# A change to a kernel

A Trainium2 kernel in raw Bass. Each change is traced through the code before it is run; then its result is given, and at the end why.

## The inputs

From the reference program:

~~~python
D_MODEL = 1024
BATCH = 1
SEQ = 1024
DEPTH = 1
DEC_BATCH = 8
DEC_SEQ = 1
PAST_LEN = 8192
PAGE_SIZE = 128
H_RET = 8
DK_RET = 64
DV_RET = 64
RET_WIDTH = H_RET * DV_RET
RET_CHUNK = 128
RET_ROPE_BASE = 10000.0
H_ATT = 8
HD_ATT = 64
ATT_WIDTH = H_ATT * HD_ATT
ATT_ROPE_THETA = 500000.0
ROT_DIMS = HD_ATT // 4
DILATIONS = ((128, 1), (512, 4), (2048, 16))
WINDOW_MAX = 2048
Q_BLOCK = 128
MIX_WIDTH = RET_WIDTH + ATT_WIDTH
PROJ_WIDTH = 4 * RET_WIDTH + 3 * ATT_WIDTH
PROJ_SPLITS = (RET_WIDTH, 2 * RET_WIDTH, 3 * RET_WIDTH, 4 * RET_WIDTH,
               4 * RET_WIDTH + ATT_WIDTH, 4 * RET_WIDTH + 2 * ATT_WIDTH)
D_FF = 2816
CONV_W = 3
PLE_DIM = 256
LN_EPS = 1e-5
ALPHA = (2 * DEPTH) ** 0.25
BETA = (8 * DEPTH) ** -0.25
kernel_name = "hymba_retnet_dilated_convffn_step"
_drawn_inputs = setup_inputs
def setup_inputs(seed: int = 0) -> dict:
    key = jax.random.key(seed)
    ks = jax.random.split(key, 22)
    f32 = jnp.float32
    win_buf = min(WINDOW_MAX, PAST_LEN)
    two_f = 2 * D_FF
    def nrm(k, shape, scale):
        return jax.random.normal(k, shape, f32) * scale
    return {
        'x_prompt': nrm(ks[0], (BATCH, SEQ, D_MODEL), 1.0),
        'x_sample': nrm(ks[1], (DEC_BATCH, DEC_SEQ, D_MODEL), 1.0),
        'cache_k_win': nrm(ks[2], (DEPTH, DEC_BATCH, win_buf, H_ATT, HD_ATT), 1.0),
        'cache_v_win': nrm(ks[3], (DEPTH, DEC_BATCH, win_buf, H_ATT, HD_ATT), 1.0),
        'state_ret': nrm(ks[4], (DEPTH, DEC_BATCH, H_RET, DK_RET, DV_RET), 0.5),
        'state_conv': nrm(ks[5], (DEPTH, DEC_BATCH, CONV_W - 1, two_f), 1.0),
        'p_prompt': nrm(ks[6], (DEPTH, BATCH, SEQ, PLE_DIM), 1.0),
        'p_sample': nrm(ks[7], (DEPTH, DEC_BATCH, DEC_SEQ, PLE_DIM), 1.0),
        'ln_in_g': 1.0 + nrm(ks[8], (D_MODEL,), 0.02),
        'ln_in_b': nrm(ks[9], (D_MODEL,), 0.02),
        'w_in': nrm(ks[10], (DEPTH, D_MODEL, PROJ_WIDTH), D_MODEL ** -0.5),
        'w_out': nrm(ks[11], (DEPTH, MIX_WIDTH, D_MODEL), BETA * MIX_WIDTH ** -0.5),
        'ln1_g': 1.0 + nrm(ks[12], (DEPTH, D_MODEL), 0.02),
        'ln1_b': nrm(ks[13], (DEPTH, D_MODEL), 0.02),
        'w_up': nrm(ks[14], (DEPTH, D_MODEL, two_f), D_MODEL ** -0.5),
        'conv_w': nrm(ks[15], (DEPTH, CONV_W, two_f), CONV_W ** -0.5),
        'conv_b': nrm(ks[16], (DEPTH, two_f), 0.02),
        'w_down': nrm(ks[17], (DEPTH, D_FF, D_MODEL), BETA * D_FF ** -0.5),
        'w_ple_gate': nrm(ks[18], (DEPTH, D_MODEL, D_MODEL), D_MODEL ** -0.5),
        'w_ple_proj': nrm(ks[19], (DEPTH, PLE_DIM, D_MODEL), BETA * PLE_DIM ** -0.5),
        'ln2_g': 1.0 + nrm(ks[20], (DEPTH, D_MODEL), 0.02),
        'ln2_b': nrm(ks[21], (DEPTH, D_MODEL), 0.02),
    }
def setup_inputs(seed=0):
    import zlib
    import numpy as np
    out = dict(_drawn_inputs(seed))
    spreads = {}
    factors = {'ln1_g': 2.824, 'ln1_b': 2.692, 'conv_b': 6.469, 'ln2_g': 2.943, 'ln2_b': 2.748}
    for name, (base, spread) in spreads.items():
        noise = np.random.default_rng([zlib.crc32(name.encode()), seed]).standard_normal(out[name].shape)
        drawn = base * np.exp(spread * noise) if base else spread * noise
        out[name] = __import__('jax').numpy.asarray(drawn.astype(out[name].dtype))
    for name, factor in factors.items():
        out[name] = (out[name] * factor).astype(out[name].dtype)
    return out
~~~

## The kernel

This version passes the check below. Parts that the changes do not touch are left out, as marked.

~~~python
from contextlib import ExitStack
import numpy as np
import concourse.bass as bass
from concourse import mybir
F32 = mybir.dt.float32
F16 = mybir.dt.float16
ALU = mybir.AluOpType
ACT = mybir.ActivationFunctionType
AX_X = mybir.AxisListType.X
ds = bass.ds
P = 128
D = 1024
SEQ = 1024
NB = 8
NT = SEQ // P
KD = D // P
H = 8
E = 64
HP = H // 2
# ... lines 20 to 24 left out
PLE = 256
EPS = 1e-5
ALPHA = 2.0 ** 0.25
S_ACT = 16.0
S_W = 64.0
UNSCALE = 1.0 / (S_ACT * S_W)
ATT_SCALE = E ** -0.5
NEG = -1e30
BASE = 4
PASSES = ((0, 0), (0, 1), (1, 0))
def build(nc, x_prompt, x_sample, cache_k, cache_v, state_ret, state_conv, p_prompt, p_sample,
# ... lines 36 to 40 left out
    with outer:
        stage = ["all"]
        def sb(stack, name, shape, dt=F32):
            return stack.enter_context(nc.sbuf_tensor(f"{stage[0]}_{name}", shape, dt))
        own, before = [], []
        def sems(names):
            made = [nc.alloc_semaphore(name=f"{stage[0]}_{n}") for n in names.split()]
            own.extend(made)
            return made
# ... lines 50 to 71 left out
        PS = outer.enter_context(nc.psum_tensor("PS", [P, 8, 512], F32))
# ... lines 73 to 75 left out
        IDENT = sb(outer, "IDENT", [P, P])
        EPSC = sb(outer, "EPSC", [P, 2])
        MTS = sb(outer, "MTS", [P, 2, KD, NB], F16)
        CW = sb(outer, "CW", [P, 4, 2 * NCH])
# ... lines 80 to 84 left out
        MT = sb(mid, "MT", [P, 2, KD, SEQ], F16)
# ... lines 86 to 90 left out
        ROPE = sb(tables, "R_ROPE", [P, NT + 1, 2, E // 2])
# ... lines 92 to 95 left out
        with ExitStack() as st:
# ... lines 97 to 113 left out
            with nc.Block() as block:
# ... lines 115 to 149 left out
                def _(dve):
# ... lines 151 to 167 left out
                    def low(t, n, b):
                        dve.wait_ge(hi_ready, BASE + t + 1)
                        nc.vector.scalar_tensor_tensor(
                            HT[:, 1, :, ds(t * P, n)], PS[:, b:b + 2].rearrange("p b (k n) -> p (b k) n", k=4)[:, :, :n],
                            S_ACT, HT[:, 0, :, ds(t * P, n)], ALU.mult, ALU.subtract).then_inc(lo_ready, 1)
# ... lines 173 to 202 left out
                def _(pool):
# ... lines 204 to 206 left out
                    def scale(t, u, n):
# ... lines 208 to 225 left out
                def _(pe):
                    pe.wait_ge(const_in, BASE + 48)
                    def turn(t, u, n):
                        pe.wait_ge(h_ready, BASE + t + 1)
                        for k in range(KD):
                            last = nc.tensor.transpose(PS[:, 2 * u + k // 4, (k % 4) * P:(k % 4) * P + n],
                                                       HS[:n, u, k * P:(k + 1) * P], IDENT[:n, :n])
                        last.then_inc(turned, 1)
# ... lines 234 to 248 left out
                def _(act):
# ... lines 250 to 256 left out
                    def split(c):
                        act.wait_ge(w_in_s[c % 2], BASE + 32 * (c // 2) + 32)
                        nc.scalar.activation(WS[:, 0, 0, 2 * c:2 * c + 2], STG[:, c % 2], ACT.Copy,
                                             scale=S_W).then_inc(whi, 1)
# ... lines 261 to 277 left out
        with ExitStack() as st:
            STATE = sb(st, "STATE", [P, HP, P])
            T1 = sb(st, "T1", [P, 256])
            T2 = sb(st, "T2", [P, 256])
            QK = sb(st, "QK", [P, 2, 256])
            QKT = sb(st, "QKT", [P, 2, 256])
# ... lines 284 to 295 left out
            TB, SB, OB, UB, RB = PS[:, 2, 0:256], PS[:, 3:5, 0:P], PS[:, 7, 0:P], PS[:, 7, P:2 * P], PS[:, 6, 0:P]
            def Z(s):
# ... lines 298 to 327 left out
            with nc.Block() as block:
# ... lines 329 to 410 left out
                def _(act):
                    def body(act, p, kind):
                        cols = 384 if kind == "last" else 512
                        for s in range(nsteps(kind)):
                            if kind != "after":
# ... lines 416 to 422 left out
                                else:
                                    act.wait_ge(zs_out, BASE + 16 * p)
                                    nc.scalar.activation(ZS[:NB, 256:384], Z(s)[:NB, 256:384], ACT.Copy, scale=UNSCALE)
                                    nc.scalar.activation(ZS[:NB, 384:512], Z(s)[:NB, 384:512], ACT.Silu,
                                                         scale=UNSCALE).then_inc(v_ready, 1)
                            q, t = tile_at(s, 1, p, kind)
                            if t is not None:
# ... lines 430 to 432 left out
                                nc.scalar.activation(QKT[:, t % 2], TB, ACT.Copy).then_inc(qkt_ready, 1)
                            q, t = tile_at(s, 4, p, kind)
                            if t is not None:
                                act.wait_ge(r_turned, BASE + 8 * q + t + 1)
                                nc.scalar.activation(MT[:, 0, q, t * P:(t + 1) * P], RB, ACT.Copy, scale=S_ACT).then_inc(rhi, 1)
                            if s in (1, 3, 5, 7) and kind != "after":
                                c = s // 2
                                act.wait_ge(w_in_s[c % 2], BASE + 64 * p + 32 * (c // 2) + 32)
                                if c == 0:
                                    act.wait_ge(z_ready, BASE + 9 * p)
                                nc.scalar.activation(WS[:, (p + 1) % 2, 0, 2 * c:2 * c + 2, 0:cols], STG[:, c % 2, :, 0:cols],
                                                     ACT.Copy, scale=S_W).then_inc(whi, 1)
                    staggered(body)(act)
                @block.vector
                def _(dve):
                    nc.vector.memset(STATE[:], 0.0).then_inc(state_zero, 1)
                    dve.wait_ge(state_zero, BASE + 1)
                    def turn_pairs(p, s, n, out):
                        dve.wait_ge(z_ready, BASE + 9 * p + s + 1)
                        dve.wait_ge(rotated, BASE + 18 * p + 2 * s)
                        z = Z(s)[:n, 0:256].rearrange("p (g e) -> p g e", e=E // 2)
                        for j, dst in ((0, T1), (1, T2)):
                            nc.vector.tensor_tensor(dst[:n].rearrange("p (g e) -> p g e", e=E // 2), z,
                                                    ROPE[:n, s, j].unsqueeze(1).broadcast_to([n, 8, E // 2]),
                                                    ALU.mult).then_inc(halves, 1)
                        dve.wait_ge(halves, BASE + 18 * p + 2 * s + 2)
                        c, d, o = (x[:n].rearrange("p (g a e) -> p g a e", a=2, e=E // 2) for x in (T1, T2, out))
                        nc.vector.tensor_tensor(o[:, :, 0], c[:, :, 0], d[:, :, 1], ALU.subtract).then_inc(rotated, 1)
                        nc.vector.tensor_tensor(o[:, :, 1], c[:, :, 1], d[:, :, 0], ALU.add).then_inc(rotated, 1)
                    def body(dve, p, kind):
                        cols = 384 if kind == "last" else 512
                        for s in range(nsteps(kind)):
# ... lines 465 to 473 left out
                            if t is not None:
                                dve.wait_ge(out_ready, BASE + 8 * q + t - 3)
                                dve.wait_ge(qkt_ready, BASE + 8 * q + t + 1)
                                dve.wait_ge(rotated, BASE + 18 * q + 2 * t + 2)
                                nc.vector.tensor_tensor(QG[:, t % 4], QKT[:, t % 2, 0:P], GQ[:, q, :], ALU.mult).then_inc(qg_ready, 1)
# ... lines 479 to 481 left out
                            if t is not None:
                                dve.wait_ge(scored, BASE + 8 * q + t + 1)
# ... lines 484 to 487 left out
                            if t is not None:
                                dve.wait_ge(out_ready, BASE + 8 * q + t + 1)
                                for h in range(2):
                                    r = slice(h * E, (h + 1) * E)
                                    mm = nc.vector.scalar_tensor_tensor(STATE[r, q, h * E:(h + 1) * E], STATE[r, q, h * E:(h + 1) * E],
                                                                        GCH[r, q:q + 1] if isinstance(q, int) else GCH[r, ds(q, 1)],
                                                                        UB[r, h * E:(h + 1) * E], ALU.mult, ALU.add)
                                mm.then_inc(state_ready, 1)
                                for h in range(2):
                                    nc.vector.bn_stats(BST[:, h], OB[:, h * E:(h + 1) * E]).then_inc(stats, 1)
# ... lines 498 to 502 left out
                                nc.vector.tensor_scalar(VE[:], MV[:, :, 1], EPS, None, ALU.add).then_inc(var_ready, 1)
                            qu, u = tile_at(s, 4, p, kind)
                            if u is not None:
                                dve.wait_ge(rhi, BASE + 8 * qu + u + 1)
                                nc.vector.scalar_tensor_tensor(MT[:, 1, qu, u * P:(u + 1) * P], RB, S_ACT,
                                                               MT[:, 0, qu, u * P:(u + 1) * P], ALU.mult, ALU.subtract).then_inc(rlo, 1)
                            if s in (1, 3, 5, 7) and kind != "after":
                                c = s // 2
                                dve.wait_ge(whi, BASE + 4 * p + c + 1)
                                nc.vector.scalar_tensor_tensor(WS[:, (p + 1) % 2, 1, 2 * c:2 * c + 2, 0:cols], STG[:, c % 2, :, 0:cols],
                                                               S_W, WS[:, (p + 1) % 2, 0, 2 * c:2 * c + 2, 0:cols],
                                                               ALU.mult, ALU.subtract).then_inc(w_free, 1)
                            if t is not None:
                                dve.wait_ge(rstd_ready, BASE + 8 * q + t + 1)
                                for h in range(2):
                                    nc.vector.tensor_scalar(RN[:, h * E:(h + 1) * E], OB[:, h * E:(h + 1) * E], MV[:, h, 0:1],
                                                            RSTD[:, h:h + 1], ALU.subtract, ALU.mult).then_inc(normed, 1)
# ... lines 520 to 524 left out
                def _(pool):
                    count_from_base(pool)
                    with pool.Fori(0, HP * NT) as n:
# ... lines 528 to 531 left out
        stage[0] = "attention"
        with ExitStack() as st:
            NG = HP * (NT + 1)
            NA = HP * NT
            LS, LP = 2, 5
            S_P = 1024.0
            ROPE = sb(st, "ROPE", [P, NT + 1, 2, E // 8])
# ... lines 539 to 556 stand in the diff
                p, q = divmod(g, NT + 1)
                return (NT * p + q, p, q) if 0 <= g < NG and q < NT else (None, None, None)
            def reach(g, lag):
                i, p, q = tile_of(g - LS - 1)
                if i is not None:
# ... lines 562 to 575 stand in the diff
                if g >= NG:
                    return [(4 * (HP - 1) + k, HP - 1, k) for k in (4 + 2 * (g - NG), 5 + 2 * (g - NG)) if k < KD]
                if p == HP - 1:
                    return [(4 * p + s - 4, p, s - 4)] if 4 <= s < NT else []
                return [(4 * p + s // 2, p, s // 2)] if s in (1, 3, 5, 7) else []
            def weights(p, c):
                if p == HP - 1:
                    return WS[:, c // 4, :, 2 * (c % 4):2 * (c % 4) + 2], STG[:, c % 2]
                return WS[:, (p + 1) % 2, :, 2 * c:2 * c + 2, 0:384], STG[:, c % 2, :, 0:384]
            with nc.Block() as block:
                @block.sync
                def _(sp):
                    sp.sem_inc(w_free, 2)
                    for dst, src in ((ROPE, c_rope_att), (MASK, c_mask)):
                        sp.dma_start(dst[:], src).then_inc(tab_in, 16)
                    def load_w(p, c):
                        sp.wait_ge(w_free, BASE + 4 * p + c + 1)
                        if p == HP - 1:
                            sp.dma_start(STG[:, c % 2], w_out[0, c * P:(c + 1) * P].rearrange("p (c n) -> p c n", c=2)).then_inc(w_in_s[c % 2], 16)
                            return
# ... lines 596 to 609 stand in the diff
                        p, s = divmod(g, NT + 1)
                        sp.wait_ge(rotated, BASE + 2 * g + 2)
                        for j, pr, sm in ((1, kwin_p, kwin_s), (2, vwin_p, vwin_s)):
# ... lines 613 to 625 stand in the diff
                            sp.wait_ge(p_lo, BASE + x + 1)
                            if i >= 2:
                                sp.wait_ge(o_ready, BASE + i - 1)
                            sp.dma_start_transpose(PRT[:, x % 4, 0:2 * (q + 1)],
# ... lines 630 to 636 stand in the diff
                                load_w(p, c)
                        if g == NG + 1:
# ... lines 639 to 665 stand in the diff
                        p, s = divmod(g, NT + 1)
                        n = P if s < NT else NB
                        if s == 0:
                            pe.wait_ge(w_free, BASE + 4 * p + 2)
                        if g >= 2:
                            pe.wait_ge(copied, BASE + g - 1)
                        for k in range(KD):
                            for a, b in PASSES:
                                mm = nc.tensor.matmul(Z[:n, g % 2, 0:384], HT[:, a, k, s * P:s * P + n],
# ... lines 675 to 687 stand in the diff
                            for a, b in PASSES:
                                for h in range(2):
                                    r = slice(h * E, (h + 1) * E)
                                    mm = nc.tensor.matmul(PS[:, 2 + 2 * h + c, 0:n * P], QKT[r, p % 2, q, 2 * a],
                                                          QKT[r, p % 2, 4 * c:4 * c + n, 2 * b + 1],
                                                          start=(a, b) == (0, 0), stop=(a, b) == (1, 0))
                        mm.then_inc(scored, 1)
                    def values(g):
                        i, p, q = tile_of(g)
                        if i is None:
                            return
                        for h in range(2):
# ... lines 700 to 711 stand in the diff
                        mm.then_inc(o_ready, 1)
# ... lines 713 to 733 stand in the diff
                        if i is None:
                            for x in range(max(0, reach(g - 1, 1)), reach(g, 1)):
                                high(x)
                            return
                        for x in (2 * i, 2 * i + 1):
                            exponential(x)
                            if x > reach(g - 1, 1):
                                high(x - 1)
                    def split(g):
                        for n, p, c in split_of(g):
                            if p < HP - 1:
# ... lines 745 to 747 left out
                            act.wait_ge(z_ready, BASE + (NT + 1) * (p if c < 4 else HP))
                            if p == HP - 1:
                                act.wait_ge(o_ready, BASE + NT * p)
                            dst, src = weights(p, c)
                            nc.scalar.activation(dst[:, 0], src, ACT.Copy, scale=S_W).then_inc(whi, 1)
                    def copy(g):
                        if g >= NG:
                            return
# ... lines 756 to 789 stand in the diff
                        nc.vector.tensor_scalar(SUM[:, b:b + 1], SUM[:, b:b + 1], 1.0 / S_P, None, ALU.mult).then_inc(scaled, 1)
                        dve.wait_ge(scaled, BASE + x + 1)
                        nc.vector.reciprocal(RCP[:, b:b + 1], SUM[:, b:b + 1]).then_inc(rcp_ready, 1)
                    def low(x):
# ... lines 794 to 800 stand in the diff
                        if i is None:
                            for x in range(max(0, reach(g - 1, 1)), reach(g, 1)):
                                invert(x)
# ... lines 804 to 848 stand in the diff
        R8 = NB * H
        PAT = 3
        LOG3 = float(np.log(3.0)) / ATT_SCALE
        with ExitStack() as st:
            ROW = sb(st, "ROW", [P, 7, E])
            GAM = sb(st, "GAM", [P, 1])
            OWN = sb(st, "OWN", [P, H])
# ... lines 856 to 871 left out
            MX = sb(st, "MX", [P, 2])
            SUM = sb(st, "SUM", [P, 2])
# ... lines 874 to 876 left out
            (tab_in, row_in, ss_in, k_free, v_free, s_done, s_turned, sr_ready, chain, exp_done, p_turned, pbd_ready,
             pv_done, var_ready, rstd_ready, ret_done, att_done, state_out, ms_turned, mhi, new_ready,
             half_sums, summed, pbd_zero, pool_c) = sems(
                "tab_in row_in ss_in k_free v_free s_done s_turned sr_ready chain exp_done p_turned pbd_ready "
                    "pv_done var_ready rstd_ready ret_done att_done state_out ms_turned mhi new_ready "
                    "half_sums summed pbd_zero pool_c")
            k_in = sems("k_in0 k_in1")
            v_in = sems("v_in0 v_in1 v_in2 v_in3")
            def mix_parts(odd, j):
                r = slice(odd * E, (odd + 1) * E)
                src = MPS[r, j * R8:(j + 1) * R8].rearrange("p (b k t) -> p t k b", b=NB, t=2)[:, odd]
                return src, MTS[r, :, j * HP:(j + 1) * HP]
            def v_slot(b):
                return (VC if b % 4 < 2 else KC)[:, b % 2]
            SPS, PTS, OPS = PS[:R8, 4, 0:PAT * P], PS[:, 5, 0:PAT * R8], PS[:R8, 6]
            MPS = PS[:, 4, 0:2 * R8]
            RPS = PS[:R8, 7, 0:E]
# ... lines 894 to 896 left out
            with nc.Block() as block:
                @block.sync
                def _(sp):
                    def load_k(b):
# ... lines 901 to 903 left out
                        sp.dma_start(QB[:, b], scratch[4, b:b + 1].broadcast_to([P, HW])).then_inc(k_in[b % 2], 16)
# ... lines 905 to 915 left out
                    sp.dma_start(OWN[:R8], c_own).then_inc(tab_in, 16)
# ... lines 917 to 934 left out
                def _(pool):
# ... lines 936 to 945 left out
                    then(nc.gpsimd.tensor_tensor(OUTER[:], QKH[:, 1].unsqueeze(2).broadcast_to(whole),
                                                 ROW[:, 2].unsqueeze(1).broadcast_to(whole), ALU.mult))
                    then(nc.gpsimd.tensor_tensor(SS[:], SS[:], GAM[:].unsqueeze(2).broadcast_to(whole), ALU.mult))
                    nc.gpsimd.tensor_tensor(SS[:], SS[:], OUTER[:], ALU.add).then_inc(new_ready, 1)
# ... lines 950 to 961 left out
                def _(dve):
# ... lines 963 to 1008 left out
                    for odd in range(2):
                        for j in range(2):
                            src, dst = mix_parts(odd, j)
                            nc.vector.scalar_tensor_tensor(dst[:, 1], src, S_ACT, dst[:, 0], ALU.mult, ALU.subtract)
                @block.scalar
                def _(act):
                    act.wait_ge(sr_ready, BASE + 1)
                    nc.scalar.activation(SR[:R8], SR[:R8], ACT.Exp, scale=ATT_SCALE, bias=SUM[:R8, 1:2],
                                         accum_out=SUM[:R8, 0:1]).then_inc(exp_done, 1)
                    act.wait_ge(ms_turned, BASE + 1)
                    for odd in range(2):
                        for j in range(2):
                            src, dst = mix_parts(odd, j)
# ... lines 1022 to 1056 left out
        with ExitStack() as st:
# ... lines 1058 to 1062 left out
            PR = sb(st, "PR", [P, 2, PLE])
# ... lines 1064 to 1076 left out
            TB, GB, EB, PB = PS[:, 4:6], PS[:, 2:4], PS[:, 0:2], PS[:, 6, 0:PLE]
# ... lines 1078 to 1080 left out
            with nc.Block() as block:
# ... lines 1082 to 1102 left out
                def _(pe):
# ... lines 1104 to 1107 left out
                    def turn(t, n):
                        pe.wait_ge(h1_ready, BASE + t + 1)
                        pe.wait_ge(lo_ready, BASE + t)
                        for k in range(KD):
                            mm = nc.tensor.transpose(TB[:, k // 4, (k % 4) * P:(k % 4) * P + n], H1[:n, k * P:(k + 1) * P],
                                                     IDENT[:n, :n])
                        mm.then_inc(turned, 1)
# ... lines 1115 to 1162 left out
                def _(act):
# ... lines 1164 to 1172 left out
                    def high_p(t, u, n):
                        act.wait_ge(p_turned, BASE + t + 1)
                        nc.scalar.activation(PT[:, u, 0, :, 0:n], PB.rearrange("p (k n) -> p k n", k=2)[:, :, :n], ACT.Copy,
                                             scale=S_ACT).then_inc(phi, 1)
# ... lines 1177 to 1215 left out
                def _(dve):
# ... lines 1217 to 1238 left out
                    def low(t, n):
                        dve.wait_ge(hi_ready, BASE + t + 1)
                        nc.vector.scalar_tensor_tensor(HT[:, 1, :, ds(t * P, n)], TB.rearrange("p b (k n) -> p (b k) n", k=4)[:, :, :n],
                                                       S_ACT, HT[:, 0, :, ds(t * P, n)], ALU.mult, ALU.subtract).then_inc(lo_ready, 1)
# ... lines 1243 to 1246 left out
                    def add(t, n):
# ... lines 1248 to 1291 left out
        with ExitStack() as st:
# ... lines 1293 to 1352 left out
            with nc.Block() as block:
# ... lines 1354 to 1460 left out
                def _(act):
# ... lines 1462 to 1465 left out
                    def step(c, u, l, final, g):
                        if not final:
                            up_high(c + 1, 1 - u)
                        for x, ready in ((0, a_ready), (1, g_ready)):
# ... lines 1470 to 1474 left out
                            nc.scalar.activation(CB[:, x], U(x)[:, 2, T3 - NB:], ACT.Identity, scale=CWS[:, 2, ch],
                                                 bias=CW[:, 3, ch]).then_inc(first_tap, 1)
# ... lines 1477 to 1493 left out
                def _(pool):
                    count_from_base(pool)
                    def low(c, u, l, final):
                        pool.wait_ge(hi_ready, BASE + c + 1)
                        nc.gpsimd.tensor_tensor(HG[:, 1, l, :], PRD[:], HG[:, 0, l, :], ALU.subtract).then_inc(lo_ready, 1)
                    groups(pool, lambda g, n, last: chunk_loop(pool, g, n, last, low))
                    pool.wait_ge(ln_in, BASE + 48)
                    def scale(t, u, n):
# ... lines 1502 to 1509 left out
                def _(dve):
# ... lines 1511 to 1539 left out
                    def add(count, t, u, n):
# ... lines 1541 to 1587 left out
def constants():
# ... lines 1589 to 1607 left out
    mask = np.where(count > 0, np.log(np.maximum(count, 1)) / ATT_SCALE, NEG)
# ... lines 1609 to 1635 left out
~~~

## The check

Each version is built for the chip and then run in the instruction-level simulator with its race detector on. The run must end, and the outputs must be finite and agree with the reference within bounds. A version can fail by a data race, a semaphore race, a deadlock, NaN or inf, wrong values, a read of memory that it has not written, or a refusal by the build. The simulator fills memory that was never written with NaN and refuses most reads of bytes that still belong to an earlier tile.

## Change 1, to the kernel above

~~~diff
--- before.py
+++ after.py
@@ -539,18 +539,16 @@
             MASK = sb(st, "MASK", [P, SEQ])
             T1 = sb(st, "T1", [P, 64])
             T2 = sb(st, "T2", [P, 64])
-            QKV = sb(st, "QKV", [P, 4, 384])
-            QK16 = sb(st, "QK16", [P, 2, 2, 256], F16)
+            QKV = sb(st, "QKV", [P, 3, 384])
             QKT = sb(st, "QKT", [P, 2, NT, 4, P], F16)
             V16 = (WS[:, 0, :, :, 384:512], sb(st, "V16", [P, 2, NT, P], F16))
-            PR = sb(st, "PR", [P, 3, SEQ])
+            PR = sb(st, "PR", [P, 4, SEQ])
             P16 = sb(st, "P16", [P, 4, 2 * SEQ], F16)
             PRT = sb(st, "PRT", [P, 4, 2 * NT, P], F16)
             MX = sb(st, "MX", [P, 4])
-            NMX = sb(st, "NMX", [P, 4])
             SUM = sb(st, "SUM", [P, 4])
             RCP = sb(st, "RCP", [P, 4])
-            Z, OB = PS[:, 0:2], PS[:, 6:8]
+            Z, OB, TB = PS[:, 0:2], PS[:, 6], PS[:, 7, 0:2 * P].rearrange("p (j n) -> p j n", j=2)
             def S(h):
                 return PS[:, 2 + 2 * h:4 + 2 * h].rearrange("p b n -> p (b n)")
             def tile_of(g):
@@ -562,14 +560,15 @@
                     return 2 * i + 2 - lag
                 return 2 * sum(tile_of(j)[0] is not None for j in range(g - LS))
             def stored(g):
-                return sum(48 if i % (NT + 1) == NT else 32 for i in range(g % 4, g, 4))
-            (tab_in, z_ready, copied, halves, rotated, qk_hi, qk_lo, v_hi, v_lo, scored, masked, neg_ready, exp_ready, rcp_ready,
+                return sum(48 if i % (NT + 1) == NT else 32 for i in range(g % 3, g, 3))
+            def tiles(g):
+                return sum(tile_of(j)[0] is not None for j in range(g + 1))
+            (tab_in, z_ready, copied, halves, rotated, turned, qk_hi, qk_lo, v_hi, v_lo, scored, masked, exp_ready, rcp_ready,
              p_hi, p_lo, o_ready, mhi, mlo, w_free, whi, scaled) = sems(
-                "tab_in z_ready copied halves rotated qk_hi qk_lo v_hi v_lo scored masked neg_ready exp_ready rcp_ready "
+                "tab_in z_ready copied halves rotated turned qk_hi qk_lo v_hi v_lo scored masked exp_ready rcp_ready "
                     "p_hi p_lo o_ready mhi mlo w_free whi scaled")
             w_in_s = sems("w_in_s0 w_in_s1")
-            out_st = sems("out_st0 out_st1 out_st2 out_st3")
-            qk_turned = sems("qk_turned0 qk_turned1")
+            out_st = sems("out_st0 out_st1 out_st2")
             p_turned = sems("p_turned0 p_turned1 p_turned2 p_turned3")
             def split_of(g):
                 p, s = divmod(g, NT + 1)
@@ -596,14 +595,6 @@
                         for k in range(2):
                             sp.dma_start(STG[:, c % 2, k, 0:384].rearrange("p (j n) -> p j n", j=3),
                                          w_in_v[:, 2 * c + k, 4:7, p + 1, :]).then_inc(w_in_s[c % 2], 16)
-                    def turn_qk(g):
-                        i, p, q = tile_of(g)
-                        if i is not None:
-                            sp.wait_ge(qk_lo, BASE + i + 1)
-                            sp.wait_ge(qk_turned[i % 2], BASE + 16 * (i // 2))
-                            if p >= 2:
-                                sp.wait_ge(scored, BASE + NT * (p - 1))
-                            sp.dma_start_transpose(QKT[:, p % 2, q], QK16[:, i % 2].rearrange("p a n -> p (a n)")).then_inc(qk_turned[i % 2], 16)
                     def store(g):
                         if not 0 <= g < NG:
                             return
@@ -613,13 +604,13 @@
                             cols = slice(j * P, (j + 1) * P)
                             if s < NT:
                                 sp.dma_start(pr.rearrange("a b (t p) h e -> p (a b t) (h e)", p=P)[:, s, p * P:(p + 1) * P],
-                                             QKV[:, g % 4, cols]).then_inc(out_st[g % 4], 16)
+                                             QKV[:, g % 3, cols]).then_inc(out_st[g % 3], 16)
                             else:
                                 sp.dma_start(sm.rearrange("a b t h e -> (a b t) (h e)")[:, p * P:(p + 1) * P],
-                                             QKV[:NB, g % 4, cols]).then_inc(out_st[g % 4], 16)
+                                             QKV[:NB, g % 3, cols]).then_inc(out_st[g % 3], 16)
                         if s == NT:
                             sp.dma_start(scratch[4:7, :, p * P:(p + 1) * P].rearrange("j b n -> b j n"),
-                                         QKV[:NB, g % 4].rearrange("b (j n) -> b j n", j=3)).then_inc(out_st[g % 4], 16)
+                                         QKV[:NB, g % 3].rearrange("b (j n) -> b j n", j=3)).then_inc(out_st[g % 3], 16)
                     def turn_p(g):
                         for x in range(max(0, reach(g - 1, 2)), reach(g, 2)):
                             i, q = x // 2, x // 2 % NT
@@ -630,7 +621,6 @@
                                                    P16[:, x % 4, 0:2 * (q + 1) * P]).then_inc(p_turned[x % 4], 16)
                     for g in range(NG + LP + 2):
                         p, s = divmod(g, NT + 1)
-                        turn_qk(g - 1)
                         store(g - 1)
                         if g < NG:
                             for c in ({0: (0, 1), 5: (2,), 6: (3,), 7: (4,), 8: (5,)} if p == HP - 1 else {0: (0, 1), 2: (2,), 4: (3,)}).get(s, ()):
@@ -639,27 +629,40 @@
                             load_w(HP - 1, 6)
                             load_w(HP - 1, 7)
                         turn_p(g)
-                    for u in range(4):
+                    for u in range(3):
                         sp.wait_ge(out_st[u], BASE + stored(NG + u))
                     clear_before(sp)
                 @block.gpsimd
                 def _(pool):
                     count_from_base(pool)
-                    for g in range(NG):
+                    def rotate(g):
+                        s = g % (NT + 1)
+                        n = P if s < NT else NB
+                        pool.wait_ge(copied, BASE + g + 1)
+                        o = QKV[:n, g % 3, 0:256].rearrange("p (g e) -> p g e", g=4)
+                        z = o[:, :, 0:16].rearrange("p g (a e) -> p g a e", a=2)
+                        c, d = (x[:n].rearrange("p (g a e) -> p g a e", a=2, e=8) for x in (T1, T2))
+                        for j, dst in ((0, c), (1, d)):
+                            nc.gpsimd.tensor_tensor(dst, z, ROPE[:n, s, j].unsqueeze(1).unsqueeze(1).broadcast_to([n, 4, 2, 8]),
+                                                    ALU.mult).then_inc(halves, 1)
+                        pool.wait_ge(halves, BASE + 2 * g + 2)
+                        nc.gpsimd.tensor_tensor(o[:, :, 0:8], c[:, :, 0], d[:, :, 1], ALU.subtract).then_inc(rotated, 1)
+                        nc.gpsimd.tensor_tensor(o[:, :, 8:16], c[:, :, 1], d[:, :, 0], ALU.add).then_inc(rotated, 1)
+                    def split_v(g):
                         i, p, q = tile_of(g)
                         if i is None:
-                            continue
-                        pool.wait_ge(rotated, BASE + 2 * g + 2)
-                        if i >= 2:
-                            pool.wait_ge(qk_turned[i % 2], BASE + 16 * (i // 2))
-                        nc.gpsimd.tensor_scalar(QK16[:, i % 2, 0], QKV[:, g % 4, 0:256], 1.0, None, ALU.mult).then_inc(qk_hi, 1)
-                        pool.wait_ge(qk_hi, BASE + i + 1)
-                        nc.gpsimd.tensor_tensor(QK16[:, i % 2, 1], QKV[:, g % 4, 0:256], QK16[:, i % 2, 0], ALU.subtract).then_inc(qk_lo, 1)
+                            return
                         if p >= 2:
                             pool.wait_ge(o_ready, BASE + NT * (p - 1))
-                        nc.gpsimd.tensor_scalar(V16[p % 2][:, 0, q], QKV[:, g % 4, 256:384], 1.0, None, ALU.mult).then_inc(v_hi, 1)
+                        nc.gpsimd.tensor_scalar(V16[p % 2][:, 0, q], QKV[:, g % 3, 256:384], 1.0, None, ALU.mult).then_inc(v_hi, 1)
                         pool.wait_ge(v_hi, BASE + i + 1)
-                        nc.gpsimd.tensor_tensor(V16[p % 2][:, 1, q], QKV[:, g % 4, 256:384], V16[p % 2][:, 0, q], ALU.subtract).then_inc(v_lo, 1)
+                        nc.gpsimd.tensor_tensor(V16[p % 2][:, 1, q], QKV[:, g % 3, 256:384], V16[p % 2][:, 0, q], ALU.subtract).then_inc(v_lo, 1)
+                    pool.wait_ge(tab_in, BASE + 32)
+                    for g in range(NG):
+                        if g:
+                            pool.wait_ge(rotated, BASE + 2 * g)
+                        rotate(g)
+                        split_v(g)
                 @block.tensor
                 def _(pe):
                     def project(g):
@@ -675,13 +678,21 @@
                                                       WS[:, p % 2, b, k, 0:384], start=(k == 0 and (a, b) == (0, 0)),
                                                       stop=(k == KD - 1 and (a, b) == (1, 0)))
                         mm.then_inc(z_ready, 1)
+                    def turn(g):
+                        i, p, q = tile_of(g)
+                        if i is None:
+                            return
+                        pe.wait_ge(rotated, BASE + 2 * g + 2)
+                        if i:
+                            pe.wait_ge(qk_lo, BASE + i)
+                        for j in range(2):
+                            mm = nc.tensor.transpose(TB[:, j], QKV[:, g % 3, j * P:(j + 1) * P], IDENT[:])
+                        mm.then_inc(turned, 1)
                     def score(g):
                         i, p, q = tile_of(g)
                         if i is None:
                             return
-                        pe.wait_ge(qk_turned[i % 2], BASE + 16 * (i // 2 + 1))
-                        if i >= 1:
-                            pe.wait_ge(qk_turned[(i - 1) % 2], BASE + 16 * ((i - 1) // 2 + 1))
+                        pe.wait_ge(qk_lo, BASE + i + 1)
                         pe.wait_ge(masked, BASE + 2 * i)
                         for c in range(q // 4 + 1):
                             n = min(4, q + 1 - 4 * c)
@@ -700,12 +711,12 @@
                             x = 2 * i + h
                             pe.wait_ge(p_turned[x % 4], BASE + 16 * (x // 4 + 1))
                         pe.wait_ge(v_lo, BASE + i + 1)
-                        if q % 4 == 0 and i >= 8:
-                            pe.wait_ge(mlo, BASE + i // 4 - 1)
+                        if q % 4 == 0 and i:
+                            pe.wait_ge(mlo, BASE + i // 4)
                         for kb in range(q + 1):
                             for a, b in PASSES:
                                 for h in range(2):
-                                    mm = nc.tensor.matmul(OB[h * E:(h + 1) * E, q // 4, (q % 4) * P:(q % 4 + 1) * P],
+                                    mm = nc.tensor.matmul(OB[h * E:(h + 1) * E, (q % 4) * P:(q % 4 + 1) * P],
                                                           V16[p % 2][:, b, kb, h * E:(h + 1) * E],
                                                           PRT[:, (2 * i + h) % 4, a * (q + 1) + kb],
                                                           start=(kb == 0 and (a, b) == (0, 0)), stop=(kb == q and (a, b) == (1, 0)))
@@ -713,21 +724,22 @@
                     for g in range(NG + LP):
                         if g < NG:
                             project(g)
+                        turn(g - 1)
                         score(g - LS)
                         values(g - LP)
                 @block.scalar
                 def _(act):
                     def exponential(x):
                         w = (x // 2 % NT + 1) * P
-                        act.wait_ge(neg_ready, BASE + x + 1)
-                        nc.scalar.activation(PR[:, x % 3, 0:w], PR[:, x % 3, 0:w], ACT.Exp, scale=ATT_SCALE,
-                                             bias=NMX[:, x % 4:x % 4 + 1], accum_out=SUM[:, x % 4:x % 4 + 1]).then_inc(exp_ready, 1)
+                        act.wait_ge(masked, BASE + x + 1)
+                        nc.scalar.activation(PR[:, x % 4, 0:w], PR[:, x % 4, 0:w], ACT.Exp, scale=-1.0,
+                                             bias=MX[:, x % 4:x % 4 + 1], accum_out=SUM[:, x % 4:x % 4 + 1]).then_inc(exp_ready, 1)
                     def high(x):
                         w = (x // 2 % NT + 1) * P
                         act.wait_ge(rcp_ready, BASE + x + 1)
                         if x >= 4:
                             act.wait_ge(p_turned[x % 4], BASE + 16 * (x // 4))
-                        nc.scalar.activation(P16[:, x % 4, 0:w], PR[:, x % 3, 0:w], ACT.Identity,
+                        nc.scalar.activation(P16[:, x % 4, 0:w], PR[:, x % 4, 0:w], ACT.Identity,
                                              scale=RCP[:, x % 4:x % 4 + 1]).then_inc(p_hi, 1)
                     def soften(g):
                         i, p, q = tile_of(g - LS - 1)
@@ -756,34 +768,41 @@
                         s = g % (NT + 1)
                         n = P if s < NT else NB
                         act.wait_ge(z_ready, BASE + g + 1)
-                        if g >= 4:
-                            act.wait_ge(out_st[g % 4], BASE + stored(g))
-                            act.wait_ge(v_lo, BASE + g - 3 - (g - 4) // (NT + 1) - (1 if (g - 4) % (NT + 1) == NT else 0))
-                        nc.scalar.activation(QKV[:n, g % 4], Z[:n, g % 2, 0:384], ACT.Copy, scale=UNSCALE).then_inc(copied, 1)
+                        if g >= 3:
+                            act.wait_ge(out_st[g % 3], BASE + stored(g))
+                            act.wait_ge(v_lo, BASE + tiles(g - 3))
+                            act.wait_ge(turned, BASE + tiles(g - 3))
+                        nc.scalar.activation(QKV[:n, g % 3], Z[:n, g % 2, 0:384], ACT.Copy, scale=UNSCALE).then_inc(copied, 1)
+                    def turned_high(g):
+                        i, p, q = tile_of(g)
+                        if i is not None:
+                            act.wait_ge(turned, BASE + i + 1)
+                            if p >= 2:
+                                act.wait_ge(scored, BASE + NT * (p - 1))
+                            nc.scalar.activation(QKT[:, p % 2, q, 0:2], TB, ACT.Copy).then_inc(qk_hi, 1)
                     def out(g):
                         i, p, q = tile_of(g)
                         if i is not None and q % 4 == 3:
                             act.wait_ge(o_ready, BASE + i + 1)
-                            nc.scalar.activation(MT[:, 0, HP + p, (q - 3) * P:(q + 1) * P], OB[:, q // 4], ACT.Copy,
+                            nc.scalar.activation(MT[:, 0, HP + p, (q - 3) * P:(q + 1) * P], OB, ACT.Copy,
                                                  scale=S_ACT / S_P).then_inc(mhi, 1)
                     for g in range(NG + LP + 2):
                         soften(g)
                         split(g)
                         out(g - LP - 1)
                         copy(g)
+                        turned_high(g - 1)
                 @block.vector
                 def _(dve):
                     dve.wait_ge(tab_in, BASE + 32)
                     def mask(x):
                         w = (x // 2 % NT + 1) * P
                         dve.wait_ge(scored, BASE + x // 2 + 1)
-                        dve.wait_ge(p_lo, BASE + x - 2)
+                        if x >= 4:
+                            dve.wait_ge(p_lo, BASE + x - 3)
                         nc.vector.tensor_tensor_reduce(
-                            out=PR[:, x % 3, 0:w], in0=S(x % 2)[:, 0:w], in1=MASK[:, SEQ - w:SEQ], scale=1.0, scalar=3 * NEG,
-                            op0=ALU.add, op1=ALU.max, accum_out=MX[:, x % 4:x % 4 + 1]).then_inc(masked, 1)
-                        dve.wait_ge(masked, BASE + x + 1)
-                        nc.vector.tensor_scalar(NMX[:, x % 4:x % 4 + 1], MX[:, x % 4:x % 4 + 1], -ATT_SCALE, None,
-                                                ALU.mult).then_inc(neg_ready, 1)
+                            out=PR[:, x % 4, 0:w], in0=S(x % 2)[:, 0:w], in1=MASK[:, SEQ - w:SEQ], scale=-ATT_SCALE, scalar=-3 * NEG,
+                            op0=ALU.add, op1=ALU.min, accum_out=MX[:, x % 4:x % 4 + 1]).then_inc(masked, 1)
                     def invert(x):
                         b = x % 4
                         dve.wait_ge(exp_ready, BASE + x + 1)
@@ -794,7 +813,7 @@
                         w = (x // 2 % NT + 1) * P
                         dve.wait_ge(rcp_ready, BASE + x + 1)
                         dve.wait_ge(p_hi, BASE + x + 1)
-                        nc.vector.scalar_tensor_tensor(P16[:, x % 4, w:2 * w], PR[:, x % 3, 0:w], RCP[:, x % 4:x % 4 + 1],
+                        nc.vector.scalar_tensor_tensor(P16[:, x % 4, w:2 * w], PR[:, x % 4, 0:w], RCP[:, x % 4:x % 4 + 1],
                                                        P16[:, x % 4, 0:w], ALU.mult, ALU.subtract).then_inc(p_lo, 1)
                     def soften(g):
                         i, p, q = tile_of(g - LS - 1)
@@ -804,45 +823,38 @@
                             for x in range(max(0, reach(g - 1, 2)), reach(g, 2)):
                                 low(x)
                             return
-                        for x in (2 * i, 2 * i + 1):
-                            mask(x)
-                            if x > max(0, reach(g - 1, 1)):
-                                invert(x - 1)
-                            if x > 1 + max(0, reach(g - 1, 2)):
-                                low(x - 2)
+                        x = 2 * i
+                        mask(x)
+                        if x > reach(g - 1, 1):
+                            invert(x - 1)
+                        mask(x + 1)
+                        if x > 1 + reach(g - 1, 2):
+                            low(x - 2)
+                        invert(x)
+                        if x > reach(g - 1, 2):
+                            low(x - 1)
                     def split(g):
                         for n, p, c in split_of(g):
                             dve.wait_ge(whi, BASE + n + 1)
                             dst, src = weights(p, c)
                             nc.vector.scalar_tensor_tensor(dst[:, 1], src, S_W, dst[:, 0], ALU.mult, ALU.subtract).then_inc(w_free, 1)
-                    def rotate(g):
-                        if g >= NG:
-                            return
-                        s = g % (NT + 1)
-                        n = P if s < NT else NB
-                        dve.wait_ge(copied, BASE + g + 1)
-                        dve.wait_ge(rotated, BASE + 2 * g)
-                        o = QKV[:n, g % 4, 0:256].rearrange("p (g e) -> p g e", g=4)
-                        z = o[:, :, 0:16].rearrange("p g (a e) -> p g a e", a=2)
-                        c, d = (x[:n].rearrange("p (g a e) -> p g a e", a=2, e=8) for x in (T1, T2))
-                        for j, dst in ((0, c), (1, d)):
-                            nc.vector.tensor_tensor(dst, z, ROPE[:n, s, j].unsqueeze(1).unsqueeze(1).broadcast_to([n, 4, 2, 8]),
-                                                    ALU.mult).then_inc(halves, 1)
-                        dve.wait_ge(halves, BASE + 2 * g + 2)
-                        nc.vector.tensor_tensor(o[:, :, 0:8], c[:, :, 0], d[:, :, 1], ALU.subtract).then_inc(rotated, 1)
-                        nc.vector.tensor_tensor(o[:, :, 8:16], c[:, :, 1], d[:, :, 0], ALU.add).then_inc(rotated, 1)
+                    def turned_low(g):
+                        i, p, q = tile_of(g)
+                        if i is not None:
+                            dve.wait_ge(qk_hi, BASE + i + 1)
+                            nc.vector.tensor_tensor(QKT[:, p % 2, q, 2:4], TB, QKT[:, p % 2, q, 0:2], ALU.subtract).then_inc(qk_lo, 1)
                     def out(g):
                         i, p, q = tile_of(g)
                         if i is not None and q % 4 == 3:
                             dve.wait_ge(mhi, BASE + i // 4 + 1)
                             w = MT[:, :, HP + p, (q - 3) * P:(q + 1) * P]
-                            nc.vector.scalar_tensor_tensor(w[:, 1], OB[:, q // 4], S_ACT / S_P, w[:, 0], ALU.mult,
+                            nc.vector.scalar_tensor_tensor(w[:, 1], OB, S_ACT / S_P, w[:, 0], ALU.mult,
                                                            ALU.subtract).then_inc(mlo, 1)
                     for g in range(NG + LP + 2):
                         soften(g)
                         split(g)
                         out(g - LP - 1)
-                        rotate(g)
+                        turned_low(g - 1)
         proj.close()
         end_stage()
         stage[0] = "samples"
~~~

### Trace

1. Hunks in order.
- Buffers: `QKV` 4→3 slots, `QK16` and `NMX` removed, `PR` 3→4 slots. `OB` becomes bank 6 alone and `TB` is bank 7, columns 0..255, as [P, 2, P].
- Semaphores: `turned` in; `neg_ready` and `qk_turned*` out; three `out_st`. `stored` uses modulus 3; `tiles` is new.
- SP: `turn_qk` removed, `store` re-indexed.
- Pool: takes `rotate` and keeps `split_v`.
- PE: gains `turn`; `score` waits `qk_lo`; `values` waits `mlo` sooner.
- ACT: `exponential` uses `MX` with scale -1; `copy` has new waits; `turned_high` is new.
- DVE: `mask` folds in the scale, `soften` is reordered, `turned_low` replaces `rotate`.

2. Space. `QK16` frees 2048 B, `QKV` 1536 B and `NMX` 16 B; `PR` adds 4096 B. Net growth is 496 B per partition. Other allocations are left out, so no total is formed.

3. QKT layout. The old transpose filled blocks as (hi q, hi k, lo q, lo k). `turned_high` writes blocks 0:2 from TB (j=0 is q, j=1 is k); `turned_low` writes 2:4 as `TB - hi`. `score` reads `2 * a` for q and `2 * b + 1` for k: the same order. Shapes are [P, 2, 128] throughout. The DVE subtract has one PSUM input and one SBUF input with an fp16 SBUF output, which is legal. The fp32 transposes write fp32 PSUM.

4. Bank 7. Can PE overwrite TB under a reader? `turn` for tile i waits `qk_lo` >= BASE+i, so the low of tile i-1 is complete. That low waited `qk_hi`, which follows the ACT read. ACT and DVE reads are ordered by `qk_hi`, so they never meet in the bank either; the Trainium skill's PSUM page makes even read against read a collision.

5. Bank 6. With one bank, q=4 reuses the columns of q=0. For i=4, `values` waits `mlo` >= BASE+1, the DVE read of group 0; i=8 waits BASE+2; i=28 waits BASE+7. Each DVE read waits `mhi`, so the ACT read is covered. For q=1..3 no engine reads the bank. Each `start` clears bits of the whole bank on its quadrants; finished columns keep their data, and heads h=0,1 occupy different quadrants.

6. QKV slots. `copy(3)` overwrites slot 0. Its readers besides `rotate(0)` are the two stores (`stored(3)` = 32), `split_v` (`v_lo` >= BASE+`tiles(0)`=1) and the transposes (`turned` >= BASE+1). A middle trip, g=11: slot 2 held tile 8, a sample tile. `stored(11)` sums i=2,5,8 as 32+32+48=112, matching three DMAs for the sample. `tiles(8)`=8 is right, since the sample gives no V split or turn. `rotate(8)` is covered because its store waited `rotated`. At the end `stored(36+u)` covers i=u..33+u, all twelve tiles of each slot.

7. Pool rotation. `rotate(g)` waits `copied` BASE+g+1, and `tab_in` BASE+32 for ROPE. T1/T2 reuse is guarded by `pool.wait_ge(rotated, BASE + 2 * g)`; the two combines wait `halves` 2g+2 before reading T1/T2 and overwriting z. No GpSimd operand lies in PSUM. `split_v` lost its `rotated` wait but reads columns 256:384 only, which rotation leaves alone, and `copied` was waited just before. PE and SP see columns that were only copied through `rotated`, which follows Pool's wait on `copied`.

8. QKT reuse. For p=2, ACT waits `scored` >= BASE+8, all scores of pair 0. For p=3 it waits 16. DVE follows through `qk_hi`.

9. Softmax formula. `out` becomes -ATT_SCALE·(S+MASK), the reduction is a minimum seeded with 3e30, and Exp computes exp(-out + min), which equals exp(ATT_SCALE·(s - max)). Masked entries are about 1.25e29 and give exp 0. This rests on `scale` multiplying the result of `op0` before `op1`. The Trainium skill does not say; the old scale of 1.0 does not test it. If it were applied only to in0, masked values would become the minimum and the result would be wrong. The operand order of the call favours the first reading, but this stays open.

10. Softmax slots. `mask(x)` for x>=4 waits `p_lo` BASE+x-3, so `low(x-4)` is done. That implies `high`, `invert` and `exponential` of x-4 are done, so PR, MX, SUM and RCP with slot x%4 are all free.

11. DVE self-wait. Is `low(x-4)` always issued before `mask(x)`? At g=3, i=0: `reach(2, ·)`=0, so mask 0, mask 1, invert 0. At i=1: mask 2, invert 1, mask 3, low 0, invert 2, low 1. At i=2: mask 4 needs low 0 and mask 5 needs low 1, both already issued. At a sample gap after i=7: invert 15, low 14, low 15. Then i=8 has `reach`=16, so it issues only mask 16, mask 17 and invert 16. No entry is skipped or doubled. The last flush repeats the gap.

12. ACT against DVE. ACT runs exp 2i, high 2i-1, exp 2i+1, high 2i. DVE runs mask 2i, invert 2i-1, mask 2i+1, low 2i-2, invert 2i, low 2i-1. `invert(2i)` needs exp 2i, which depends only on mask 2i and high 2i-1; `low(2i-1)` needs high 2i-1, after invert 2i-1. No cycle.

13. Cross-engine order at step g. PE does project(g), turn(g-1), score(g-2), values(g-5). `turn(g-1)` needs rotate(g-1), from ACT's copy at step g-1, and the low of tile g-2 from DVE step g-1. `score(g-2)` needs that low and the masks of tile g-3, at the head of DVE step g, which need the score issued at PE step g-1. ACT's `copy(g)` precedes `turned_high(g-1)` and needs PE's project(g), which comes before turn(g-1); its slot waits point to step g-2 or earlier. `values` at q%4==0 waits DVE's `out` of the same step, which needs only the previous PE step's values. SP's stores at step g-2 are not held by later work, as its turns wait on DVE of their own step. No cycle appears.

14. Semaphore waits. Each new count has one producing engine besides the base count, and the DMA semaphores are waited only at full totals of 32/48 multiples. `neg_ready` and `qk_turned` have no remaining waits in the printed lines.

15. Weighing. The riskiest new access is PE's overwrite of TB, closed by `pe.wait_ge(qk_lo, BASE + i)`; next is the three-slot QKV reuse, closed by the `turned`, `v_lo` and `out_st` waits in `copy`. The one open point is the meaning of `scale` in the reduction. No fault follows from the printed lines, so the forecast is that this version passes.

Verdict before the run: it passes the check (chance of passing: 84 in 100).

### Result

The version passed the check. It also gave the right result on a Trainium2 chip.

## Why change 1 passed

A near version failed with a data race:

~~~text
PsumBankConflict: PSUM bank conflict (core 0): Activation READ(PS) and the earlier PE WRITE(PS) both use PSUM bank 1, partitions 0-31, and nothing orders them: the earlier instruction is PE instruction #1294 and engine Activation is only synchronized with PE instructions through #1292.
Prior Instruction I-4719 :  PE Matmult out=[dt.float32@PS_set+896:[[4096, 128], [1, 128]]] in=[dt.float32@all_IDENT_set:[[128, 128], [1, 128]], dt.float32@attention_QKV_set+128:[[1152, 128], [1, 128]]] start_tensor_calc=True stop_tensor_calc=True is_transpose=True tile_size=(128, 128) tile_position=(0, 0)  update:S[attention_turned]++1
[cut]
~~~

From that version to this one (the hunks that bear on the fault; 2 others are left out):

~~~diff
--- before.py
+++ after.py
@@ -549,5 +549,5 @@
             SUM = sb(st, "SUM", [P, 4])
             RCP = sb(st, "RCP", [P, 4])
-            Z, TB, OB = PS[:, 0:2], PS[:, 0:2, 384:512], PS[:, 6:8]
+            Z, OB, TB = PS[:, 0:2], PS[:, 6], PS[:, 7, 0:2 * P].rearrange("p (j n) -> p j n", j=2)
             def S(h):
                 return PS[:, 2 + 2 * h:4 + 2 * h].rearrange("p b n -> p (b n)")
@@ -712,10 +712,10 @@
                             pe.wait_ge(p_turned[x % 4], BASE + 16 * (x // 4 + 1))
                         pe.wait_ge(v_lo, BASE + i + 1)
-                        if q % 4 == 0 and i >= 8:
-                            pe.wait_ge(mlo, BASE + i // 4 - 1)
+                        if q % 4 == 0 and i:
+                            pe.wait_ge(mlo, BASE + i // 4)
                         for kb in range(q + 1):
                             for a, b in PASSES:
                                 for h in range(2):
-                                    mm = nc.tensor.matmul(OB[h * E:(h + 1) * E, q // 4, (q % 4) * P:(q % 4 + 1) * P],
+                                    mm = nc.tensor.matmul(OB[h * E:(h + 1) * E, (q % 4) * P:(q % 4 + 1) * P],
                                                           V16[p % 2][:, b, kb, h * E:(h + 1) * E],
                                                           PRT[:, (2 * i + h) % 4, a * (q + 1) + kb],
~~~

The easiest place to break was the new transpose target. PE's `turn(g - 1)` writes `TB` right after `project(g)` fills `Z`, while ACT's `copy(g)` waits for no PE work later than `z_ready`. `TB` must therefore share no bank with `Z`. The line that ensures this is `Z, OB, TB = PS[:, 0:2], PS[:, 6], PS[:, 7, 0:2 * P]...`.

In the near version `TB` was `PS[:, 0:2, 384:512]`. The message shows a transpose out at PS+896 = 512+384, column 384 of bank 1, reading `QKV`+128 (slot 0) and incrementing `turned`. ACT was ordered only through #1292, two instructions earlier. That fits #1292 as the `z_ready` matmul and the reader as `copy(g)`, likely, since the message does not name the read. The Trainium skill's PSUM page makes the conflict one of bank and quadrant, so disjoint columns do not help.

Bank 7 was freed by folding `OB` into bank 6. That makes each new group of four tiles reuse the bank, so `pe.wait_ge(mlo, BASE + i // 4)` must hold each later group's first matmul until DVE's `out` for the group before is done. DVE's `out` itself waits for ACT's through `mhi`. Within bank 7, `pe.wait_ge(qk_lo, BASE + i)` holds the next transpose until both readers finish.

The trace in hindsight. The forecast was right. Steps 4 and 5 decided it, closing banks 7 and 6 by `qk_lo` and `mlo`; the trace did not spell out that `TB` had to leave `Z`'s banks.

Step 12 is false in "exp 2i, which depends only on mask 2i and high 2i-1": except just after a sample gap, where `high(2i-1)` has already been issued, ACT issues `exponential(2i)` before `high(2i-1)`, and the last `high` before it is no later than 2i-2. No cycle follows either way.

Step 13 is loose in "waits DVE's `out` of the same step": that holds at q=4, but at q=0 the sample gap puts that `out` one step earlier, which only eases the wait.

Step 14 is false in "waited only at full totals of 32/48 multiples": `p_turned` is waited at multiples of 16, and `stored(11)` is 112.

Step 9 rested on a guess about `scale`; the right result in simulator and on chip settles that it multiplies the masked sum.

To carry over. When a change adds a PSUM target for PE, check by bank and quadrant, not by column, which other engine may still be reading there, and when a two-bank buffer shrinks to one, recount the wait that guards each reuse.
